# A change to a kernel

A Trainium2 kernel in Tile for eight cores. Each change is traced through the code before it is run; then its result is given, and at the end why.

## The inputs

From the reference program:

~~~python
D_MODEL = 1024
BATCH = 1
SEQ = 512
DEPTH = 2
CHUNK = 64
Q_BLOCK = 128
N_MEM = 256
HEAD_DIM = 64
EPS = 1e-6
A_HEADS = D_MODEL // (2 * HEAD_DIM)
IDX_HEADS = 8
IDX_DIM = 64
TOPK_MAX = 256
B_VDIM = 2 * HEAD_DIM
B_HEADS = D_MODEL // (2 * B_VDIM)
C_HEADS = D_MODEL // HEAD_DIM
C_BAND = 9
REL_CLIP = 256
T5_BUCKETS = 32
T5_MAX_DIST = 128
T5_HEADS = A_HEADS + B_HEADS
M_HEADS = 4
M_DIM = 128
D_FF = 2816
kernel_name = 'hybrid_chunk_causal_encoder'
~~~

The reference program's inputs, by name, type and shape, before any split over the cores:

~~~text
x: bfloat16 [1, 512, 1024]
mem: bfloat16 [1, 256, 1024]
t5_bias: bfloat16 [32, 12]
l0_ffn1_norm: bfloat16 [1024]
l0_ffn1_wg: bfloat16 [1024, 2816]
l0_ffn1_wu: bfloat16 [1024, 2816]
l0_ffn1_wd: bfloat16 [2816, 1024]
l0_mix_norm: bfloat16 [1024]
l0_w_in: bfloat16 [1024, 3656]
l0_a_q_norm: bfloat16 [64]
l0_a_k_norm: bfloat16 [64]
l0_idx_k_norm: bfloat16 [64]
l0_b_q_norm: bfloat16 [64]
l0_b_k_norm: bfloat16 [64]
l0_b_lq1: bfloat16 [64]
l0_b_lk1: bfloat16 [64]
l0_b_lq2: bfloat16 [64]
l0_b_lk2: bfloat16 [64]
l0_b_subln: bfloat16 [128]
l0_w_out: bfloat16 [1024, 1024]
l0_mem_norm: bfloat16 [1024]
l0_mem_src_norm: bfloat16 [1024]
l0_mem_wq: bfloat16 [1024, 512]
l0_mem_wkv: bfloat16 [1024, 1024]
l0_mem_q_norm: bfloat16 [128]
l0_mem_k_norm: bfloat16 [128]
l0_mem_wo: bfloat16 [512, 1024]
l0_ffn2_norm: bfloat16 [1024]
l0_ffn2_wg: bfloat16 [1024, 2816]
l0_ffn2_wu: bfloat16 [1024, 2816]
l0_ffn2_wd: bfloat16 [2816, 1024]
l1_ffn1_norm: bfloat16 [1024]
l1_ffn1_wg: bfloat16 [1024, 2816]
l1_ffn1_wu: bfloat16 [1024, 2816]
l1_ffn1_wd: bfloat16 [2816, 1024]
l1_mix_norm: bfloat16 [1024]
l1_w_in: bfloat16 [1024, 3072]
l1_c_q_norm: bfloat16 [64]
l1_c_k_norm: bfloat16 [64]
l1_c_rel_bias: bfloat16 [513, 16]
l1_w_out: bfloat16 [1024, 1024]
l1_mem_norm: bfloat16 [1024]
l1_mem_src_norm: bfloat16 [1024]
l1_mem_wq: bfloat16 [1024, 512]
l1_mem_wkv: bfloat16 [1024, 1024]
l1_mem_q_norm: bfloat16 [128]
l1_mem_k_norm: bfloat16 [128]
l1_mem_wo: bfloat16 [512, 1024]
l1_ffn2_norm: bfloat16 [1024]
l1_ffn2_wg: bfloat16 [1024, 2816]
l1_ffn2_wu: bfloat16 [1024, 2816]
l1_ffn2_wd: bfloat16 [2816, 1024]
~~~

## The kernel

This version passes the check below. Parts that the changes do not touch are left out, as marked.

~~~python
import math
from contextlib import ExitStack
import ml_dtypes
import numpy as np
import concourse.bass as bass
from concourse import mybir
BF = mybir.dt.bfloat16
F32 = mybir.dt.float32
ACT = mybir.ActivationFunctionType
ALU = mybir.AluOpType
AX = mybir.AxisListType
ALL8 = ("core_a", "core_b", "hbm")
GROUPS = [list(range(8))]
NEG = -1.0e30
EPS = 1e-6
T = 32
SYNC = mybir.DependencyInfo(mybir.DependencyClass.Sync, mybir.DependencyReason.DATA)
NOSYNC = mybir.DependencyInfo(mybir.DependencyClass.NoSync, mybir.DependencyReason.DATA)
I32 = mybir.dt.int32
FF = 352
MT = [(0, 128), (128, 128), (256, 96)]
LAMBDA_INIT = 0.8 - 0.6 * math.exp(0.0)
def input_shard_spec():
    spec = {"mem": (None, "hbm", None)}
    for L in range(2):
        for f in ("ffn1", "ffn2"):
            spec["l%d_%s_wg" % (L, f)] = (None, ALL8)
            spec["l%d_%s_wu" % (L, f)] = (None, ALL8)
            spec["l%d_%s_wd" % (L, f)] = (ALL8, None)
    spec["l1_w_out"] = (ALL8, None)
    spec["l1_c_rel_bias"] = (None, ALL8)
    return spec
def _bucket(rel):
    n = abs(rel)
    v = n if n < 8 else min(15, 8 + int(math.floor(math.log(n / 8) / math.log(16) * 8 + 1e-6)))
    return v + (16 if rel < 0 else 0)
def _consts():
    onehot = np.zeros((32, 640), np.float32)
    for j in range(640):
        onehot[_bucket(511 - j), j] = 1.0
    core = np.zeros((8, 1280), np.float32)
    for c in range(8):
        core[c, 0] = c % 2
        core[c, 1] = 1 - c % 2
        core[c, 512:768] = np.where(np.arange(256) < 64 * (c // 2 + 1), 0.0, NEG)
        core[c, 768:1280] = np.where(np.arange(512) < 64 * (c // 2 + 5), 0.0, NEG)
    return onehot.astype(ml_dtypes.bfloat16), core
NORMS = ["l0_ffn1_norm", "l0_mix_norm", "l0_mem_norm", "l0_ffn2_norm", "l1_ffn1_norm", "l1_mix_norm",
         "l1_mem_norm", "l1_ffn2_norm", "l0_mem_src_norm", "l1_mem_src_norm"]
HEADG = [("a", "l0_a_q_norm", "l0_a_k_norm"), ("idx", "l0_idx_k_norm", "l0_idx_k_norm"),
# ... lines 51 to 54 left out
class K:
    def __init__(self, tc, ins, outs):
        self.tc, self.nc, self.ins, self.out = tc, tc.nc, ins, outs[0]
        self.es = ExitStack()
        e = self.es.enter_context
        self.cst = e(tc.tile_pool(name="cst", bufs=1))
        self.wf = e(tc.tile_pool(name="wf", bufs=2))
        self.w1 = e(tc.tile_pool(name="w1", bufs=1))
        self.big = e(tc.tile_pool(name="big", bufs=1))
        self.wk = e(tc.tile_pool(name="wk", bufs=2))
        self.sm = e(tc.tile_pool(name="sm", bufs=4))
        self.dr = e(tc.tile_pool(name="dr", bufs=1, space=bass.MemoryType.DRAM))
        self.pa = e(tc.tile_pool(name="pa", bufs=4, space=bass.MemoryType.PSUM))
        self.pb = e(tc.tile_pool(name="pb", bufs=2, space=bass.MemoryType.PSUM))
# ... lines 69 to 72 left out
    def acc(self, dt=F32, n=512):
        return self.pa.tile([128, n], dt, name="acc")
    def sacc(self, dt=F32, n=512):
        return self.pb.tile([128, n], dt, name="sacc")
    def pacc(self):
        return self.pb.tile([128, 512], F32, name="pacc")
    def setup(self):
        nc, ins, cst = self.nc, self.ins, self.cst
        x_sb = self.wk.tile([64, 1024], BF, name="x_sb", tag="p", bufs=3)
        self.pid = nc.sync.partition_id()
        for h in range(2):
            nc.sync.dma_start(out=x_sb[T * h:T * h + T, :], in_=ins["x"][0, bass.ds(self.pid * T + 256 * h, T), :])
        g0r = cst.tile([8, 128], BF, name="g0r")
        nc.sync.dma_start(out=g0r[:], in_=ins["l0_ffn1_norm"][:].rearrange("(k p) -> k p", p=128))
        self.memb = self.big.tile([128, 1024], BF, name="memb", tag="act1")
        self.wf0 = self.load_ffn("l0_ffn1", down=False)
        nc.sync.dma_start(out=self.memb[:], in_=ins["mem"][0])
        self.idf = cst.tile([128, 128], F32, name="idf")
        nc.gpsimd.memset(self.idf[:], 0.0)
        nc.gpsimd.affine_select(out=self.idf[:], in_=self.idf[:], compare_op=ALU.not_equal, fill=1.0, base=0,
                                pattern=[[-1, 128]], channel_multiplier=1)
        self.idb = cst.tile([128, 128], BF, name="idb")
        nc.vector.tensor_copy(self.idb[:], self.idf[:])
        self.J = cst.tile([128, 128], BF, name="J")
        nc.gpsimd.memset(self.J[:], 0.0)
        nc.gpsimd.affine_select(out=self.J[:], in_=self.J[:], compare_op=ALU.not_equal, fill=1.0, base=-127,
                                pattern=[[1, 128]], channel_multiplier=1)
        self.ones = cst.tile([128, 128], F32, name="ones")
        nc.vector.memset(self.ones[:], 1.0)
        self.bd64 = cst.tile([128, 128], F32, name="bd64")
# ... lines 103 to 105 left out
        self.epst = cst.tile([128, 1], F32, name="epst")
        nc.vector.memset(self.epst[:], EPS)
        nc.scalar.preload_act_table_set("natural_log_exp_and_others")
        self.epsq = cst.tile([128, 1], F32, name="epsq")
        nc.vector.memset(self.epsq[:], EPS * EPS)
        self.c80 = cst.tile([128, 1], F32, name="c80")
        nc.vector.memset(self.c80[:], 80.0)
        self.onese = cst.tile([128, 128], F32, name="onese")
# ... lines 114 to 116 left out
        g0 = cst.tile([128, 8], F32, name="g0")
        nc.vector.tensor_copy(g0[:], gp[:])
        self.gn = {"l0_ffn1_norm": g0[:]}
        self.hT = [cst.tile([128, 8, T], F32, name="hT%d" % h) for h in range(2)]
        xp = self.sacc(BF, 512)
        for k in range(8):
            nc.tensor.transpose(xp[:, 64 * k:64 * k + 64], x_sb[:, 128 * k:128 * k + 128], self.idb[0:64, 0:64])
        xv = xp[:].rearrange("p (k t) -> p k t", t=64)
        for h in range(2):
            nc.vector.tensor_copy(self.hT[h][:], xv[:, :, T * h:T * h + T])
    def setup2(self):
        nc, ins, cst = self.nc, self.ins, self.cst
        onehot_np, core_np = _consts()
        gall = cst.tile([128, 128], BF, name="gall")
        nc.vector.memset(gall[:], 0.0)
        self.load_mem_kv(0)
        self.load_mem_kv(1)
        for i, n in enumerate(NORMS):
            self.ld(nc.sync, gall[8 * i:8 * i + 8, :], ins[n][:].rearrange("(k p) -> k p", p=128))
        for i, (_, a, b) in enumerate(HEADG):
            r = 80 + i
            if b is None:
                self.ld(nc.gpsimd, gall[r:r + 1, :], ins[a][:].unsqueeze(0))
            else:
                self.ld(nc.gpsimd, gall[r:r + 1, 0:64], ins[a][:].unsqueeze(0))
                self.ld(nc.gpsimd, gall[r:r + 1, 64:128], ins[b][:].unsqueeze(0))
        gp = self.sacc(BF, 128)
        nc.tensor.transpose(gp[:], gall[:], self.idb[:])
        self.g = cst.tile([128, 128], F32, name="g")
        nc.vector.tensor_copy(self.g[:], gp[:])
        self.gcol = {n: self.g[:, 80 + i:81 + i] for i, (n, _, _) in enumerate(HEADG)}
        self.gn = {n: self.g[:, 8 * i:8 * i + 8] for i, n in enumerate(NORMS)}
        for n, s in (("bq", 0.125), ("cq", 0.125), ("mq0", 128 ** -0.5), ("mq1", 128 ** -0.5), ("subln", 1.0 - LAMBDA_INIT)):
            nc.vector.tensor_scalar_mul(self.gcol[n], self.gcol[n], s)
        nc.vector.tensor_scalar_mul(self.gcol["a"][0:64], self.gcol["a"][0:64], 0.125)
        core_d = nc.inline_tensor(core_np, name="core_np")
        oh_d = nc.inline_tensor(onehot_np, name="onehot_np")
        cc = cst.tile([128, 2], F32, name="cc")
        self.ld(nc.sync, cc[:], core_d[bass.ds(self.pid, 1), 0:2].to_broadcast([128, 2]))
        self.par, self.npar = cc[:, 0:1], cc[:, 1:2]
        self.pen = cst.tile([32, 768], F32, name="pen")
        self.ld(nc.sync, self.pen[:], core_d[bass.ds(self.pid, 1), 512:1280].to_broadcast([32, 768]))
        self.fold = cst.tile([128, 32], F32, name="fold")
        self.E = cst.tile([32, 4, 128], BF, name="E")
        nc.vector.memset(self.E[:], 0.0)
        for d in range(4):
            c = slice(32 * d, 32 * d + 32)
            nc.vector.tensor_copy(self.fold[c], self.idf[c, c])
            nc.vector.tensor_copy(self.E[:, d, c], self.idf[0:32, 0:32])
        self.oh = cst.tile([32, 640], BF, name="oh")
        self.ld(nc.sync, self.oh[:], oh_d[:, :])
        mg = cst.tile([128, 10], F32, name="mg")
        nc.vector.memset(mg[:], 0.0)
        self.mg = {}
        for i, (n, src, lo, hi) in enumerate((("aq", "a", 0, 64), ("bq0", "bq", 0, 64), ("bq1", "bq", 64, 128),
                                              ("cq0", "cq", 0, 64), ("cq1", "cq", 64, 128))):
            nc.vector.tensor_copy(mg[lo:hi, i:i + 1], self.gcol[src][lo:hi])
            self.mg[n] = mg[:, i:i + 1]
        nc.vector.tensor_mul(mg[:, 5:6], self.gcol["subln"], self.npar)
        nc.vector.tensor_mul(mg[:, 6:7], self.gcol["subln"], self.par)
        self.mg["sub_np"], self.mg["sub_p"] = mg[:, 5:6], mg[:, 6:7]
    def ld(self, eng, out, in_):
        d = eng.dma_start(out=out, in_=in_)
        if self.gate is not None:
            self.tc.add_manual_dep(d.ins, self.gate.ins.name, SYNC, reason="paced load")
        return d
    def load_ffn(self, p, down=True):
        nc, ins = self.nc, self.ins
        wg = self.wf.tile([128, 8, FF], BF, name="wg")
        wu = self.wf.tile([128, 8, FF], BF, name="wu")
        wd = self.wf.tile([128, 3, 1024], BF, name="wd")
        self.ld(self.nc.sync, wg[:], ins[p + "_wg"][:, :].rearrange("(k p) c -> p k c", p=128))
        self.ld(self.nc.sync, wu[:], ins[p + "_wu"][:, :].rearrange("(k p) c -> p k c", p=128))
        if down:
            self.load_down(p, wd)
        return wg, wu, wd
    def load_down(self, p, wd):
        w = self.ins[p + "_wd"]
        self.ld(self.nc.sync, wd[:, 0:2, :], w[0:256, :].rearrange("(k p) c -> p k c", p=128))
        self.ld(self.nc.sync, wd[0:96, 2, :], w[256:352, :])
    def wtile(self, name, shape, tag=None):
        return self.w1.tile(shape, BF, name=name, tag=tag or name)
    def colload(self, dst, w, start, n):
        self.ld(self.nc.sync, dst, w[:, bass.ds(start, n)].rearrange("(k p) c -> p k c", p=128))
    def load_mem_kv(self, L):
        if L == 0:
            self.wkv = self.wtile("wkv", [128, 2, 8, 256], "wo")
        t = self.wkv[:, L]
        w = self.ins["l%d_mem_wkv" % L]
        j = self.pid // 2
        self.colload(t[:, :, 0:128], w, j * 128, 128)
        self.colload(t[:, :, 128:256], w, j * 128 + 512, 128)
        return t
    def load_mem(self, L):
        wq = self.wtile("wq%d" % L, [128, 8, 512], "wq")
        wo = self.wtile("wo%d" % L, [128, 4, 1024], "wo")
        self.ld(self.nc.sync, wq[:], self.ins["l%d_mem_wq" % L][:, :].rearrange("(k p) c -> p k c", p=128))
        self.ld(self.nc.sync, wo[:], self.ins["l%d_mem_wo" % L][:, :].rearrange("(k p) c -> p k c", p=128))
        return wq, wo
    def load_mix0(self):
        w, pid, nc = self.ins["l0_w_in"], self.pid, self.nc
        j = pid // 2
        wa = self.wtile("wa", [128, 8, 128])
        self.colload(wa[:, :, 0:64], w, pid * 64, 64)
        self.colload(wa[:, :, 64:128], w, pid * 64 + 512, 64)
        wbq = self.wtile("wbq", [128, 8, 128])
        self.colload(wbq[:], w, j * 128 + 2120, 128)
        wbk = self.wtile("wbk", [128, 8, 128])
        self.colload(wbk[:], w, j * 128 + 2632, 128)
        wv = self.wtile("wv", [128, 8, 128])
        self.colload(wv[:], w, j * 128 + 3144, 128)
        wi = self.wtile("wi", [128, 8, 584])
        self.ld(self.nc.sync, wi[:], w[:, 1536:2120].rearrange("(k p) c -> p k c", p=128))
        wik = self.wtile("wik", [128, 8, 128])
        self.colload(wik[:, :, 64:128], w, pid * 64 + 1024, 64)
        wo = self.ins["l0_w_out"]
        woa = self.wtile("woa", [128, 1024])
        self.ld(self.nc.sync, woa[0:64, :], wo[bass.ds(pid * 64, 64), :])
        self.ld(self.nc.sync, woa[64:128, :], wo[bass.ds(pid * 64, 64), :])
        wob = self.wtile("wob", [128, 1024])
        self.ld(self.nc.sync, wob[:], wo[bass.ds(j * 128 + 512, 128), :])
        return wa, wbq, wbk, wv, wi, wik, woa, wob
    def load_mix1(self):
        w, pid, nc = self.ins["l1_w_in"], self.pid, self.nc
        wq = self.wtile("wcq", [128, 8, 128], "wa")
        wk = self.wtile("wck", [128, 8, 128], "wbq")
        wv = self.wtile("wcv", [128, 8, 128], "wbk")
        for i, t in enumerate((wq, wk, wv)):
            self.colload(t[:], w, pid * 128 + 1024 * i, 128)
        woc = self.wtile("woc", [128, 1024], "woa")
        self.ld(self.nc.sync, woc[:], self.ins["l1_w_out"][:, :])
        return wq, wk, wv, woc
    def toeplitz(self, rows, n, name, row):
        nc = self.nc
        t = self.wk.tile([128, n], BF, name=name, tag="ptS") if n > 512 else self.cst.tile([128, n], BF, name=name)
        if n > 512:
            nc.vector.memset(t[:, 512:n], NEG)
        src = rows[row:row + 1, 0:640]
        ap = bass.AP(src.tensor, src.offset, [[1, 128], [1, 512]])
        nc.gpsimd.dma_start(out=t[:, 0:512], in_=ap)
        nc.vector.memset(t[64:128, 448:512], NEG)
        return t
    def biases(self):
        nc, pid = self.nc, self.pid
        t5c = self.cst.tile([32, 2], BF, name="t5c")
        self.ld(nc.sync, t5c[:, 0:1], self.ins["t5_bias"][:, bass.ds(pid, 1)])
        self.ld(nc.sync, t5c[:, 1:2], self.ins["t5_bias"][:, bass.ds(pid // 2 + 8, 1)])
        r0 = self.wk.tile([2, 640], BF, name="r0", tag="p", bufs=3)
        ps = self.sacc()
        nc.tensor.matmul(ps[0:2, :], t5c[:], self.oh[:, 0:512], start=True, stop=True)
        ps2 = self.sacc()
        nc.tensor.matmul(ps2[0:2, 0:128], t5c[:], self.oh[:, 512:640], start=True, stop=True)
        nc.scalar.copy(r0[:, 0:512], ps[0:2, :])
        nc.scalar.copy(r0[:, 512:640], ps2[0:2, 0:128])
        d0 = self.dr.tile([2, 640], BF, name="d0")
        nc.gpsimd.dma_start(out=d0[:, :], in_=r0[:])
        self.biasA = self.toeplitz(d0, 512, "biasA", 0)
        biasB = self.toeplitz(d0, 640, "biasB", 1)
        self.bX = self.cst.tile([128, 256], BF, name="bX")
        self.bY = self.cst.tile([128, 512], BF, name="bY")
        tmp = self.wk.tile([128, 512], F32, name="tf", tag="tf")
        nc.vector.tensor_scalar_mul(tmp[:, 0:256], biasB[:, 384:640], self.npar)
        nc.vector.scalar_tensor_tensor(out=self.bX[:], in0=biasB[:, 256:512], scalar=self.par, in1=tmp[:, 0:256],
                                       op0=ALU.mult, op1=ALU.add)
        tmp = self.wk.tile([128, 512], F32, name="tf", tag="tf")
        nc.vector.tensor_scalar_mul(tmp[:], biasB[:, 0:512], self.npar)
        nc.vector.scalar_tensor_tensor(out=self.bY[:], in0=biasB[:, 128:640], scalar=self.par, in1=tmp[:],
                                       op0=ALU.mult, op1=ALU.add)
        rbt = self.cst.tile([128, 4, 2], BF, name="rbt")
        self.ld(nc.sync, rbt[:], self.ins["l1_c_rel_bias"][1:513, :].rearrange("(b p) h -> p b h", p=128))
        pr = self.sacc()
        for m in range(3):
            nc.tensor.matmul(pr[0:2, 128 * m:128 * m + 128], rbt[:, 3 - m, :], self.J[:], start=True, stop=True)
        r1 = self.wk.tile([2, 640], BF, name="r1", tag="p", bufs=3)
        nc.vector.memset(r1[:], 0.0)
        nc.vector.tensor_copy(r1[:, 255:639], pr[0:2, 0:384])
        nc.vector.tensor_copy(r1[:, 0:255], pr[0:2, 0:1].to_broadcast([2, 255]))
        d1 = self.dr.tile([2, 640], BF, name="d1")
        nc.gpsimd.dma_start(out=d1[:, :], in_=r1[:])
        self.biasC = [self.toeplitz(d1, 512, "biasC%d" % i, i) for i in range(2)]
    def lam(self):
        nc, ins = self.nc, self.ins
        lt = self.cst.tile([128, 4, 64], BF, name="lt")
        for i, n in enumerate(("lq1", "lk1", "lq2", "lk2")):
            self.ld(nc.sync, lt[:, i, :], ins["l0_b_" + n][:].unsqueeze(0).to_broadcast([128, 64]))
        pr = self.cst.tile([128, 2, 64], F32, name="lpr")
        nc.vector.tensor_mul(pr[:], lt[:, 0:4:2, :], lt[:, 1:4:2, :])
        s = self.cst.tile([128, 2], F32, name="lsum")
        nc.vector.reduce_sum(s[:], pr[:], axis=AX.X)
        e = self.cst.tile([128, 2], F32, name="lexp")
        nc.scalar.activation(e[:], s[:], ACT.Exp)
        self.nlam = self.cst.tile([128, 1], F32, name="nlam")
        nc.vector.tensor_scalar(out=self.nlam[:], in0=e[:, 0:1], scalar1=e[:, 1:2], scalar2=LAMBDA_INIT,
                                op0=ALU.subtract, op1=ALU.add)
        nc.vector.tensor_scalar_mul(self.nlam[:], self.nlam[:], -1.0)
    def rstd(self, out, ms, scale, bias):
        self.nc.scalar.activation(out, ms, ACT.Ln, scale=scale, bias=bias)
        self.nc.scalar.activation(out, out, ACT.Exp, scale=-0.5)
    def sumsq_own(self, h):
        hT = self.hT[h]
        sq = self.wk.tile([128, 8, T], F32, name="sqo", tag="tf")
        self.nc.scalar.activation(sq[:], hT[:], ACT.Square)
        sk = self.sm.tile([128, T], F32, name="sk%d" % h)
        self.nc.vector.reduce_sum(sk[:], sq[:].rearrange("p k t -> p t k"), axis=AX.X)
        return sk
    def gained(self, gname, h):
        hg = self.wk.tile([128, 8, T], F32, name="hg")
        self.nc.vector.tensor_tensor(out=hg[:], in0=self.hT[h][:],
                                     in1=self.gn[gname].unsqueeze(2).to_broadcast([128, 8, T]), op=ALU.mult)
        return hg
    def norm_own(self, gname, h):
        nc = self.nc
        sk = self.sumsq_own(h)
        ps = self.sacc(n=T)
        nc.tensor.matmul(ps[:], self.ones[:], sk[:], start=True, stop=True)
        hg = self.gained(gname, h)
        r = self.sm.tile([128, T], F32, name="ms")
        self.rstd(r[:], ps[:], 1.0 / 1024, self.epst[:])
        nc.vector.tensor_tensor(out=hg[:], in0=hg[:], in1=r[:].unsqueeze(1).to_broadcast([128, 8, T]), op=ALU.mult)
        mine = self.new_mine(h)
        nc.scalar.copy(mine[:, 0], hg[:])
        nc.vector.tensor_sub(mine[:, 1], hg[:], mine[:, 0])
        return mine
    def new_mine(self, h):
        return self.wk.tile([128, 2, 8, T], BF, name="mine%d" % h)
    def allgather(self, mine, h):
        every = self.big.tile([128, 8, 2, 8, T], BF, name="every%d" % h)
        ev = every[:].rearrange("p r a k t -> p r (a k t)")
        with self.tc.collective(replica_groups=GROUPS, shared_outs=[ev], sems=1, stream="ag%d" % h) as cc:
            (recv,) = cc.sems
            n = cc.remote_dma_broadcast_einops(ev, mine[:].rearrange("p a k t -> p (a k t)"), remote_sem=recv,
                                               repeat="R p f -> S p R f")
            cc.wait_inc(recv, n, acquire=[ev])
        return every
    def reduce_start(self, part, h):
        red = self.big.tile([128, 8 * T], F32, name="red%d" % h)
        pv = part[:].rearrange("p s k t -> p (s k t)")
        with self.tc.collective(replica_groups=GROUPS, shared_outs=[red[:]], shared_ins=[pv], sems=1, stream="rs%d" % h) as cc:
            (recv,) = cc.sems
            n = cc.remote_dma_broadcast_einops(red[:], pv, remote_sem=recv, reduce="R p (S f) -> S p f", op=ALU.add)
            cc.wait_inc(recv, n, acquire=[red[:]], acquire_for_writing=[pv])
        self.red[h] = red
    def reduce_end(self, h):
        hv = self.hT[h][:].rearrange("p k t -> p (k t)")
        self.nc.vector.tensor_add(hv, hv, self.red[h][:])
    def reduce_into_h(self, part, h):
        self.reduce_start(part, h)
        self.reduce_end(h)
    def split(self, hi, lo, src):
        self.nc.scalar.copy(hi, src)
        self.nc.vector.tensor_sub(lo, src, hi)
    def evac(self, part, kd, ps, scale=None):
        dst = part[:, :, kd, :]
        src = ps[:].rearrange("p (s t) -> p s t", t=T)
        self.flip ^= 1
        if self.flip:
            if scale is None:
                self.nc.scalar.copy(dst, src)
            else:
                self.nc.scalar.mul(dst, src, scale)
        else:
            if scale is None:
                self.nc.vector.tensor_copy(dst, src)
            else:
                self.nc.vector.tensor_scalar_mul(dst, src, scale)
    def new_part(self, h):
        return self.big.tile([128, 8, 8, T], F32, name="part%d" % h)
    def hook(self, hooks, key, mm):
        for k, fn in hooks:
            if k == key:
                self.gate = mm
                fn()
                self.gate = None
    def load(self, *fns):
        self.gate = self.last_mm
        for fn in fns:
            fn()
        self.gate = None
    def ffn(self, every, w, h, hooks):
        nc = self.nc
        wg, wu, wd = w
        N = 8 * T
        act = self.big.tile([128, 3, 2, N], BF, name="act%d" % h)
        for m, (o, M) in enumerate(MT):
            pg, pu = self.acc(n=N), self.acc(n=N)
            for ps, wt in ((pg, wg), (pu, wu)):
                for k in range(8):
                    for a in range(2):
                        self.last_mm = nc.tensor.matmul(ps[0:M, :], wt[:, k, o:o + M], every[:, :, a, k, :],
                                                        start=k + a == 0, stop=k + a == 8)
                        if k + a == 0 and ps is pg and (h, m) in hooks:
                            self.load(*hooks[h, m])
            s = self.wk.tile([128, N], F32, name="silu")
            nc.scalar.activation(s[0:M], pg[0:M], ACT.Relu, bias=self.c80[0:M])
            nc.scalar.activation(s[0:M], s[0:M], ACT.Exp, scale=-1.0, bias=self.c80[0:M])
            nc.scalar.activation(s[0:M], s[0:M], ACT.Identity, bias=self.ones[0:M, 0:1])
            nc.vector.reciprocal(s[0:M], s[0:M])
            nc.vector.tensor_mul(s[0:M], s[0:M], pg[0:M])
            nc.vector.tensor_mul(s[0:M], s[0:M], pu[0:M])
            self.split(act[0:M, m, 0, :], act[0:M, m, 1, :], s[0:M])
            yield 4.2, 0, 0
        part = self.new_part(h)
        for kd in range(8):
            pd = self.acc(n=N)
            for m, (o, M) in enumerate(MT):
                for a in range(2):
                    self.last_mm = nc.tensor.matmul(pd[:], wd[0:M, m, 128 * kd:128 * kd + 128], act[0:M, m, a, :],
                                                    start=m + a == 0, stop=m + a == 3)
            self.evac(part, kd, pd, 0.5)
            if kd % 2 and kd < 7:
                yield 1.6, 0, 0
        self.reduce_start(part, h)
        yield 1.6, 7.5, 1
    def proj(self, w, every):
        ps = self.acc(n=8 * T)
        for k in range(8):
            for a in range(2):
                self.last_mm = self.nc.tensor.matmul(ps[:], w[:, k], every[:, :, a, k, :], start=k + a == 0, stop=k + a == 8)
        return ps
    def token_major(self, v, lo, n, vt, c0=0):
        pt = self.pacc()
        for i in range(2):
            self.nc.tensor.transpose(pt[:, 128 * i:128 * i + 128], vt[:, 128 * i:128 * i + 128], self.idf[:])
        self.nc.vector.tensor_copy(v[:, :, lo:lo + n], pt[:, 0:256].rearrange("p (i c) -> p i c", i=2)[:, :, c0:c0 + n])
    def head_rstd(self, ps, ones, hd, n):
        nc = self.nc
        sq = self.wk.tile([128, 256], F32, name="hsq", tag="tf")
        nc.scalar.activation(sq[:, 0:n], ps[:, 0:n], ACT.Square)
        pm = self.sacc()
        nc.tensor.matmul(pm[:, 0:n], ones[:], sq[:, 0:n], start=True, stop=True)
        r = self.wk.tile([128, 256], F32, name="hr", tag="silu")
        self.rstd(r[:, 0:n], pm[:, 0:n], 1.0 / hd, self.epst[:])
        return r
    def scaled(self, out, ps, g, r):
        self.nc.vector.scalar_tensor_tensor(out=out, in0=ps, scalar=g, in1=r, op0=ALU.mult, op1=ALU.mult)
    def softmax(self, L, n, extra=None):
        nc = self.nc
        nmx = self.sm.tile([128, 1], F32, name="nmx")
        nc.vector.reduce_max(nmx[:], L[:, 0:n], axis=AX.X, negate=True)
        p = self.wk.tile([128, 512], F32, name="p", bufs=3)
        s = self.sm.tile([128, 1], F32, name="ssum")
        nc.scalar.activation(p[:, 0:n], L[:, 0:n], ACT.Exp, bias=nmx[:], accum_out=s[:])
        rs = self.sm.tile([128, 1], F32, name="rs")
        nc.vector.reciprocal(rs[:], s[:])
        return p, rs
    def pv(self, p, n, v, out, first=True):
        nc = self.nc
        nt = n // 128
        pt = self.pacc()
        for j in range(nt):
            nc.tensor.transpose(pt[:, 128 * j:128 * j + 128], p[:, 128 * j:128 * j + 128], self.idf[:])
        ptS = self.wk.tile([128, 512], F32, name="ptS")
        self.flip ^= 1
        (nc.scalar.copy if self.flip else nc.vector.tensor_copy)(ptS[:, 0:n], pt[:, 0:n])
        for j in range(nt):
            nc.tensor.matmul(out, ptS[:, 128 * j:128 * j + 128], v(j), start=j == 0, stop=j == nt - 1)
    def qk(self, L, q, ks, n):
        for i in range((n + 255) // 256):
            e = min(n, 256 * i + 256)
            self.nc.tensor.matmul(L[:, 256 * i:e], q, ks[i][:, 0:e - 256 * i], start=False, stop=e == n)
    def mix0(self, h, mine, every, w):
        nc, big, st = self.nc, self.big, self.mx
        wa, wbq, wbk, wv, wi, wik, woa, wob = w
        N = 8 * T
        nk = N * (h + 1)
        def buf(name, shape=(128, 256), dt=F32, tag=None):
            t = big.tile(list(shape), dt, name="%s%d" % (name, h), tag="%s%d" % (tag or name, h))
            st[name, h] = t
            return t
        ikn, vt, aq, ak, bk, vbt = [buf(n) for n in ("ikn", "vt", "aq", "ak", "bk", "vbt")]
        nc.vector.memset(ak[64:128], 0.0)
        if h == 0:
            nc.scalar.copy(wik[:, :, 0:64], wi[:, :, 512:576])
        pik = self.proj(wik, every)
        r = self.head_rstd(pik, self.bd64, 64, N)
        for d in range(2):
            self.scaled(ikn[64 * d:64 * d + 64], pik[0:64], self.gcol["idx"][0:64], r[0:64])
        nc.scalar.copy(vt[:], pik[:])
        yield 2.2, 0, 0
        piq = self.acc(n=4 * T)
        for q in range(4):
            for k in range(8):
                for a in range(2):
                    nc.tensor.matmul(piq[:, T * q:T * q + T], wi[:, k, 128 * q:128 * q + 128], mine[:, a, k, :],
                                     start=k + a == 0, stop=k + a == 8)
        bd = buf("bd", (128, 4, 2 * T))
# ... lines 503 to 506 left out
        for d in range(4):
            for k in range(8):
                for a in range(2):
                    nc.tensor.matmul(piw[T * d:T * d + T, :], mine[:, a, k, :], wi[:, k, 576:584],
                                     start=k + a == 0, stop=k + a == 8, tile_position=(0, T * d))
        iw = self.sm.tile([128, 2], F32, name="iw")
# ... lines 513 to 515 left out
        for j in range(2):
# ... lines 517 to 521 left out
            rl = self.wk.tile([128, 512], F32, name="rl", tag="tf")
# ... lines 523 to 525 left out
        nc.vector.tensor_add(work[:], psc[0:T, 0:nk], self.pen[:, 256 * h:256 * h + nk])
        yield 6.0, 0, 0
        pk = self.proj(wbk, every)
        r = self.head_rstd(pk, self.bd64, 64, N)
        self.scaled(bk[:], pk[:], self.gcol["bk"], r[:])
        yield 2.2, 0, 0
        pq = self.proj(wbq, every)
        r = self.head_rstd(pq, self.bd64, 64, N)
        bqs = []
        t0, t1 = ((0, 1), (1, 0))[h]
        for m in range(2):
            f = self.wk.tile([128, 256], F32, name="bqf", tag="tf")
            self.scaled(f[:], pq[:], self.mg["bq%d" % m], r[:])
            sel = buf("bq%d" % m, (128, 128))
            nc.vector.tensor_scalar_mul(sel[:], f[:, 128 * t0:128 * t0 + 128], self.npar)
            nc.vector.scalar_tensor_tensor(out=sel[:], in0=f[:, 128 * t1:128 * t1 + 128], scalar=self.par, in1=sel[:],
                                           op0=ALU.mult, op1=ALU.add)
            bqs.append(sel)
        yield 2.2, 0, 0
        pv = self.proj(wv, every)
        nc.scalar.copy(vbt[:], pv[:])
        yield 2.2, 0, 0
        pqk = self.proj(wa, every)
        r = self.head_rstd(pqk, self.bd64, 64, N)
        self.scaled(aq[:], pqk[:], self.mg["aq"], r[:])
        self.scaled(ak[0:64], pqk[64:128], self.gcol["a"][64:128], r[64:128])
        if h == 1:
            self.load(lambda: self.put("f1", self.load_ffn("l1_ffn1")))
        v = buf("v", (128, 2, 192))
        self.token_major(v, 64, 128, vbt)
        self.token_major(v, 0, 64, vt, 64)
        yield 3.0, 0, 0
        for _ in range(16):
            m8 = self.sm.tile([T, 8], F32, name="m8")
            nc.vector.max(m8[:], work[:])
            nc.vector.match_replace(out=work[:], in_to_replace=m8[:], in_values=work[:], imm_value=-3.0e38)
        msk = buf("msk", (T, nk), BF, tag="red")
        nc.vector.tensor_scalar(out=msk[:], in0=work[:], scalar1=-2.0e38, scalar2=NEG, op0=ALU.is_gt, op1=ALU.mult)
        every_m = buf("every_m", (T, 8, nk), BF)
        with self.tc.collective(replica_groups=GROUPS, shared_outs=[every_m[:]], sems=1, stream="m") as cc:
            (recv,) = cc.sems
            n = cc.remote_dma_broadcast_einops(every_m[:], msk[:], remote_sem=recv, repeat="R p f -> S p R f")
            cc.wait_inc(recv, n, acquire=[every_m[:]])
        oB = buf("oB", (128, 2, 256), BF)
        n, bias = ((256, self.bX), (512, self.bY))[h]
        vv = [st["v", i] for i in range(h + 1)]
        for m in range(2):
            L = self.acc()
            nc.tensor.matmul(L[:, 0:n], self.J[:], bias[:, 0:n], start=True, stop=False)
            self.qk(L, bqs[m][:], [st["bk", i] for i in range(h + 1)], n)
            p, rs = self.softmax(L, n)
            po = self.sacc(n=128)
            self.pv(p, n, lambda j: vv[j // 2][:, j % 2, 64:192], po[:])
            if m == 0:
                on = self.wk.tile([128, 128], F32, name="on")
                nc.vector.tensor_scalar_mul(on[:], po[:], rs[:])
            else:
                c1 = self.sm.tile([128, 1], F32, name="c1")
                nc.vector.tensor_mul(c1[:], rs[:], self.nlam[:])
                nc.vector.scalar_tensor_tensor(out=on[:], in0=po[:], scalar=c1[:], in1=on[:], op0=ALU.mult, op1=ALU.add)
        sq = self.wk.tile([128, 128], F32, name="osq", tag="ot")
        ss = self.sm.tile([128, 1], F32, name="oss")
        nc.scalar.activation(sq[:], on[:], ACT.Square, accum_out=ss[:])
        rr = self.sm.tile([128, 1], F32, name="orr")
        self.rstd(rr[:], ss[:], 1.0 / 128, self.epst[:])
        nc.vector.tensor_scalar_mul(on[:], on[:], rr[:])
        pt = self.sacc(n=128)
        nc.tensor.transpose(pt[:], on[:], self.idf[:])
        for t, g in ((t0, "sub_np"), (t1, "sub_p")):
            ot = self.wk.tile([128, 128], F32, name="ot")
            nc.vector.tensor_scalar_mul(ot[:], pt[:], self.mg[g])
            self.split(oB[:, 0, 128 * t:128 * t + 128], oB[:, 1, 128 * t:128 * t + 128], ot[:])
        yield 4.0 + 4 * h, (10, 16)[h], 1
        oA = buf("oA", (128, 256), BF)
        for il in range(2):
            n = 128 * (2 * h + il + 1)
            L = self.acc()
            nc.tensor.matmul(L[:, 0:n], self.J[:], self.biasA[:, 512 - n:512], start=True, stop=False)
            if n > 128:
                for d in range(4):
                    nc.tensor.matmul(L[:, 0:n], self.E[:, d, :], every_m[:, 4 * il + d, 0:n], start=False, stop=False)
            self.qk(L, aq[:, 128 * il:128 * il + 128], [st["ak", i] for i in range(h + 1)], n)
            p, rs = self.softmax(L, n)
            po = self.sacc(n=64)
            self.pv(p, n, lambda j: vv[j // 2][:, j % 2, 0:64], po[:])
            on = self.wk.tile([128, 64], F32, name="ona")
            nc.vector.tensor_scalar_mul(on[:], po[:], rs[:])
# ... lines 613 to 615 left out
            hi = self.wk.tile([64, 128], BF, name="hiA")
            nc.scalar.copy(oA[0:64, sl], pt[0:64, :])
            nc.vector.tensor_sub(hi[:], pt[0:64, :], oA[0:64, sl])
            nc.scalar.copy(oA[64:128, sl], hi[:])
        yield 4.0 + 4 * h, 1, 0
        part = self.new_part(h)
        for kd in range(8):
            ps = self.acc(n=N)
            cs = slice(128 * kd, 128 * kd + 128)
            nc.tensor.matmul(ps[:], wob[:, cs], oB[:, 0, :], start=True, stop=False)
            nc.tensor.matmul(ps[:], wob[:, cs], oB[:, 1, :], start=False, stop=False)
            nc.tensor.matmul(ps[:], woa[:, cs], oA[:], start=False, stop=True)
            self.evac(part, kd, ps)
        self.reduce_start(part, h)
        yield 3.2, 7.5, 1
    def mix1(self, h, every, w):
        nc, big, st = self.nc, self.big, self.mx
        wq, wk, wv, woc = w
        N = 8 * T
        cq = [big.tile([128, 256], F32, name="%s%d" % (("aq", "ak")[m], h)) for m in range(2)]
        ck = big.tile([128, 256], F32, name="bk%d" % h)
        vbt = big.tile([128, 256], F32, name="vbt%d" % h)
        v = big.tile([128, 2, 192], F32, name="v%d" % h)
        st["ck", h], st["cv", h] = ck, v
        pk = self.proj(wk, every)
        r = self.head_rstd(pk, self.bd64, 64, N)
        self.scaled(ck[:], pk[:], self.gcol["ck"], r[:])
        yield 2.2, 0, 0
        pq = self.proj(wq, every)
        r = self.head_rstd(pq, self.bd64, 64, N)
        for m in range(2):
            self.scaled(cq[m][:], pq[:], self.mg["cq%d" % m], r[:])
        yield 2.2, 0, 0
        pv = self.proj(wv, every)
        nc.scalar.copy(vbt[:], pv[:])
        self.token_major(v, 0, 128, vbt)
        yield 2.5, 0.5, 0
        vv = [st["cv", i] for i in range(h + 1)]
        oC = big.tile([128, 2, 256], BF, name="oB%d" % h)
        for il in range(2):
            n = 128 * (2 * h + il + 1)
            on = self.wk.tile([128, 128], F32, name="on")
            for m in range(2):
                L = self.acc()
                nc.tensor.matmul(L[:, 0:n], self.J[:], self.biasC[m][:, 512 - n:512], start=True, stop=False)
                self.qk(L, cq[m][:, 128 * il:128 * il + 128], [st["ck", i] for i in range(h + 1)], n)
                p, rs = self.softmax(L, n)
                po = self.sacc(n=64)
                self.pv(p, n, lambda j: vv[j // 2][:, j % 2, 64 * m:64 * m + 64], po[:])
                nc.vector.tensor_scalar_mul(on[:, 64 * m:64 * m + 64], po[:], rs[:])
            pt = self.sacc(n=128)
            nc.tensor.transpose(pt[:], on[:], self.idf[:])
            sl = slice(128 * il, 128 * il + 128)
            self.split(oC[:, 0, sl], oC[:, 1, sl], pt[:])
            yield 3.0 + 3 * h, 1, 0
        part = self.new_part(h)
        for kd in range(8):
            ps = self.acc(n=N)
            cs = slice(128 * kd, 128 * kd + 128)
            nc.tensor.matmul(ps[:], woc[:, cs], oC[:, 0, :], start=True, stop=False)
            nc.tensor.matmul(ps[:], woc[:, cs], oC[:, 1, :], start=False, stop=True)
            self.evac(part, kd, ps)
        self.reduce_start(part, h)
        yield 2.1, 7.5, 1
    def mem_kv(self, wkv):
        nc, big = self.nc, self.big
        mb = self.memb
        sq = self.big.tile([128, 1024], F32, name="msq", tag="part1")
        ss = self.sm.tile([128, 1], F32, name="oss")
        nc.scalar.activation(sq[:], mb[:], ACT.Square, accum_out=ss[:])
        rr = self.sm.tile([128, 1], F32, name="orr")
        self.rstd(rr[:], ss[:], 1.0 / 1024, self.epst[:])
        nc.vector.tensor_scalar_mul(sq[:], mb[:], rr[:])
        minekv = big.tile([128, 2, 256], F32, name="minekv", tag="every_m0")
        xmb = big.tile([128, 2, 2, 8, 128], BF, name="xm", tag="every_m1")
        xms = [xmb[:, L] for L in range(2)]
        for half in range(2):
            pt = self.sacc()
            for j in range(4):
                k = 4 * half + j
                nc.tensor.transpose(pt[:, 128 * j:128 * j + 128], sq[:, 128 * k:128 * k + 128], self.idf[:])
            ks = slice(4 * half, 4 * half + 4)
            for L in range(2):
                t = self.wk.tile([128, 4, 128], F32, name="xmt", tag="tf")
                nc.vector.tensor_tensor(out=t[:], in0=pt[:].rearrange("p (k t) -> p k t", k=4),
                                        in1=self.gn["l%d_mem_src_norm" % L][:, ks].unsqueeze(2).to_broadcast([128, 4, 128]), op=ALU.mult)
                self.split(xms[L][:, 0, ks, :], xms[L][:, 1, ks, :], t[:])
        for L in range(2):
            xm = xms[L]
            pk = self.acc(n=128)
            pvv = self.acc(n=128)
            for k in range(8):
                for a in range(2):
                    nc.tensor.matmul(pk[:], wkv[L][:, k, 0:128], xm[:, a, k, :], start=k + a == 0, stop=k + a == 8)
            for k in range(8):
                for a in range(2):
                    nc.tensor.matmul(pvv[:], xm[:, a, k, :], wkv[L][:, k, 128:256], start=k + a == 0, stop=k + a == 8)
            r = self.head_rstd(pk, self.ones, 128, 128)
            nc.vector.scalar_tensor_tensor(out=minekv[:, L, 0:128], in0=pk[:], scalar=self.gcol["mk%d" % L], in1=r[:, 0:128],
                                           op0=ALU.mult, op1=ALU.mult)
            nc.scalar.copy(minekv[:, L, 128:256], pvv[:])
        self.kv = self.cst.tile([128, 8, 2, 256], F32, name="kv")
        kvv = self.kv[:].rearrange("p r l c -> p r (l c)")
        with self.tc.collective(replica_groups=GROUPS, shared_outs=[kvv], sems=1, stream="m") as cc:
            (recv,) = cc.sems
            n = cc.remote_dma_broadcast_einops(kvv, minekv[:].rearrange("p l c -> p (l c)"), remote_sem=recv,
                                               repeat="R p f -> S p R f")
            cc.wait_inc(recv, n, acquire=[kvv])
    def mem_attn(self, L, w, h):
        nc = self.nc
        wq, wo = w
        N = 4 * T
        self.reduce_end(h)
        hg = self.gained("l%d_mem_norm" % L, h)
        mine = self.new_mine(h)
        self.split(mine[:, 0], mine[:, 1], hg[:])
        sk = self.sumsq_own(h)
        pq = self.acc(n=N)
        for i in range(4):
            for k in range(8):
                for a in range(2):
                    nc.tensor.matmul(pq[:, T * i:T * i + T], wq[:, k, 128 * i:128 * i + 128], mine[:, a, k, :],
                                     start=k + a == 0, stop=k + a == 8)
        sq = self.wk.tile([128, 256], F32, name="hsq", tag="tf")
        nc.scalar.activation(sq[:, 0:N], pq[:], ACT.Square)
        pm = self.sacc(n=N)
        nc.tensor.matmul(pm[:], self.ones[:], sq[:, 0:N], start=True, stop=False)
        nc.tensor.matmul(pm[:], self.onese[:], sk[:].unsqueeze(1).to_broadcast([128, 4, T]), start=False, stop=True)
        r = self.wk.tile([128, 256], F32, name="hr", tag="silu")
        self.rstd(r[:, 0:N], pm[:], 1.0 / 128, self.epsq[:])
        qn = self.big.tile([128, N], F32, name="qn%d" % h, tag="bq0%d" % h)
        self.scaled(qn[:], pq[:], self.gcol["mq%d" % L], r[:, 0:N])
        yield 2.3, 6.0, 1
        lg = self.acc(n=256)
        for i in range(4):
            nc.tensor.matmul(lg[T * i:T * i + T, :], qn[:, T * i:T * i + T], self.kv[:, 2 * i:2 * i + 2, L, 0:128],
                             start=True, stop=True, tile_position=(0, T * i))
        nmx = self.sm.tile([128, 1], F32, name="nmx")
        nc.vector.reduce_max(nmx[:], lg[:], axis=AX.X, negate=True)
        p = self.big.tile([128, 256], F32, name="mp%d" % h, tag="bd%d" % h)
        ssum = self.sm.tile([128, 1], F32, name="ssum")
        nc.scalar.activation(p[:], lg[:], ACT.Exp, bias=nmx[:], accum_out=ssum[:])
        rs = self.sm.tile([128, 1], F32, name="rs")
        nc.vector.reciprocal(rs[:], ssum[:])
        nc.vector.tensor_scalar_mul(p[:], p[:], rs[:])
        yield 1.7, 2.5, 1
        pt = self.pacc()
        for j in range(2):
            nc.tensor.transpose(pt[:, 128 * j:128 * j + 128], p[:, 128 * j:128 * j + 128], self.idf[:])
        ptS = self.wk.tile([128, 512], F32, name="ptS")
# ... lines 766 to 772 left out
        oM = self.big.tile([128, 2, N], BF, name="oM%d" % h, tag="bq1%d" % h)
        self.split(oM[:, 0], oM[:, 1], po[:])
        yield 2.5, 1.5, 1
        py = self.acc(n=8 * T)
        for kd in range(8):
# ... lines 778 to 782 left out
        nc.vector.tensor_add(hv, hv, py[:])
        yield 1.8, 1.5, 1
    def finish(self, h):
        nc = self.nc
        hb = self.wk.tile([128, 8 * T], BF, name="hb", tag="hg")
        nc.vector.tensor_copy(hb[:], self.hT[h][:].rearrange("p k t -> p (k t)"))
        pt = self.sacc(BF, 256)
        for k in range(8):
            q, c = k // 2, 128 * (k % 2)
            nc.tensor.transpose(pt[T * q:T * q + T, c:c + 128], hb[:, T * k:T * k + T], self.idb[:], tile_position=(0, T * q))
        ob = self.wk.tile([128, 256], BF, name="ob", tag="on")
        nc.scalar.copy(ob[:], pt[:])
        oall = self.big.tile([128, 8, 256], BF, name="oall%d" % h, tag="every%d" % h)
        with self.tc.collective(replica_groups=GROUPS, shared_outs=[oall[:]], sems=1, stream="ag%d" % h) as cc:
            (recv,) = cc.sems
            n = cc.remote_dma_broadcast_einops(oall[:], ob[:], remote_sem=recv, repeat="R p f -> S p R f")
            cc.wait_inc(recv, n, acquire=[oall[:]])
        dst = self.out[0].rearrange("(a r t) (q f) -> a q t r f", a=2, t=T, q=4)[h]
        for q in range(4):
            (nc.sync if q % 2 else nc.scalar).dma_start(out=dst[q], in_=oall[T * q:T * q + T])
    def put(self, name, value):
        self.W[name] = value
    def half_program(self, h, ev):
        W = self.W
        hooks = {(0, 0): [lambda: self.load_down("l0_ffn1", self.wf0[2]),
                          lambda: self.put("m0", self.load_mix0()),
                          lambda: self.put("f2", self.load_ffn("l0_ffn2"))],
                 (1, 1): [lambda: self.put("mem0", self.load_mem(0))]}
        for L in range(2):
            yield from self.ffn(ev, self.wf0 if L == 0 else W["f1"], h, hooks)
            self.reduce_end(h)
            mine = self.norm_own("l%d_mix_norm" % L, h)
            ev = self.allgather(mine, h)
            yield 0.2, 9.0, 0
            if L == 0:
                yield from self.mix0(h, mine, ev, W["m0"])
            else:
                yield from self.mix1(h, ev, W["m1"])
            yield from self.mem_attn(L, W["mem%d" % L], h)
            ev = self.allgather(self.norm_own("l%d_ffn2_norm" % L, h), h)
            yield 0.2, 8.0, 0
            hooks = {(1, 0): [lambda: self.put("m1", self.load_mix1())],
                     (1, 1): [lambda: self.put("mem1", self.load_mem(1))]} if L == 0 else {}
            yield from self.ffn(ev, W["f2"], h, hooks)
            self.reduce_end(h)
            if L == 0:
                ev = self.allgather(self.norm_own("l1_ffn1_norm", h), h)
                hooks = {(1, 0): [lambda: self.put("f2", self.load_ffn("l1_ffn2"))]}
                yield 0.2, 9.0, 0
            else:
                self.finish(h)
                yield 0.5, 0, 0
    def run(self):
        self.W, self.mx = {}, {}
        self.setup()
        ev = [self.allgather(self.norm_own("l0_ffn1_norm", h), h) for h in range(2)]
        self.setup2()
        self.biases()
        self.lam()
        self.mem_kv([self.wkv[:, 0], self.wkv[:, 1]])
        now = 0.0
        live = {h: (0.0, 0, self.half_program(h, ev[h])) for h in range(2)}
        while live:
            now = max(now, min(r for r, _, _ in live.values()))
            h = min((k for k, v in live.items() if v[0] <= now), key=lambda k: (1 - live[k][1], k))
            g = live[h][2]
            try:
                pe, lat, short = next(g)
            except StopIteration:
                del live[h]
                continue
            now += pe
            live[h] = (now + lat, short, g)
def kernel(tc, ins, outs):
    k = K(tc, ins, outs)
    with k.es:
        k.run()
~~~

## The check

Each version is built for the chip and then run in the instruction-level simulator with its race detector on. The run must end, and the outputs must be finite and agree with the reference within bounds. A version can fail by a data race, a semaphore race, a deadlock, NaN or inf, wrong values, a read of memory that it has not written, or a refusal by the build. The simulator fills memory that was never written with NaN and refuses most reads of bytes that still belong to an earlier tile. Tile gives a tile its slot at its first write; tiles of one tag take their slots in the order in which the code first writes them, while other ready work may be reordered; a deadlock over slots is found when the kernel is built.

## Change 1, to the kernel above

~~~diff
--- before.py
+++ after.py
@@ -14,6 +14,7 @@
 NEG = -1.0e30
 EPS = 1e-6
 T = 32
+DEBUG = False
 SYNC = mybir.DependencyInfo(mybir.DependencyClass.Sync, mybir.DependencyReason.DATA)
 NOSYNC = mybir.DependencyInfo(mybir.DependencyClass.NoSync, mybir.DependencyReason.DATA)
 I32 = mybir.dt.int32
@@ -84,8 +85,8 @@
             nc.sync.dma_start(out=x_sb[T * h:T * h + T, :], in_=ins["x"][0, bass.ds(self.pid * T + 256 * h, T), :])
         g0r = cst.tile([8, 128], BF, name="g0r")
         nc.sync.dma_start(out=g0r[:], in_=ins["l0_ffn1_norm"][:].rearrange("(k p) -> k p", p=128))
-        self.memb = self.big.tile([128, 1024], BF, name="memb", tag="act1")
-        self.wf0 = self.load_ffn("l0_ffn1", down=False)
+        self.memb = self.w1.tile([128, 1024], BF, name="memb", tag="wq")
+        self.wf0 = self.load_ffn("l0_ffn1")
         nc.sync.dma_start(out=self.memb[:], in_=ins["mem"][0])
         self.idf = cst.tile([128, 128], F32, name="idf")
         nc.gpsimd.memset(self.idf[:], 0.0)
@@ -129,8 +130,6 @@
         onehot_np, core_np = _consts()
         gall = cst.tile([128, 128], BF, name="gall")
         nc.vector.memset(gall[:], 0.0)
-        self.load_mem_kv(0)
-        self.load_mem_kv(1)
         for i, n in enumerate(NORMS):
             self.ld(nc.sync, gall[8 * i:8 * i + 8, :], ins[n][:].rearrange("(k p) -> k p", p=128))
         for i, (_, a, b) in enumerate(HEADG):
@@ -426,7 +425,7 @@
             if kd % 2 and kd < 7:
                 yield 1.6, 0, 0
         self.reduce_start(part, h)
-        yield 1.6, 7.5, 1
+        yield 1.6, 9.0, 1
     def proj(self, w, every):
         ps = self.acc(n=8 * T)
         for k in range(8):
@@ -474,7 +473,7 @@
         for i in range((n + 255) // 256):
             e = min(n, 256 * i + 256)
             self.nc.tensor.matmul(L[:, 256 * i:e], q, ks[i][:, 0:e - 256 * i], start=False, stop=e == n)
-    def mix0(self, h, mine, every, w):
+    def mix0(self, h, mine, every, w, loads):
         nc, big, st = self.nc, self.big, self.mx
         wa, wbq, wbk, wv, wi, wik, woa, wob = w
         N = 8 * T
@@ -544,13 +543,12 @@
         yield 2.2, 0, 0
         pv = self.proj(wv, every)
         nc.scalar.copy(vbt[:], pv[:])
+        self.load(*loads)
         yield 2.2, 0, 0
         pqk = self.proj(wa, every)
         r = self.head_rstd(pqk, self.bd64, 64, N)
         self.scaled(aq[:], pqk[:], self.mg["aq"], r[:])
         self.scaled(ak[0:64], pqk[64:128], self.gcol["a"][64:128], r[64:128])
-        if h == 1:
-            self.load(lambda: self.put("f1", self.load_ffn("l1_ffn1")))
         v = buf("v", (128, 2, 192))
         self.token_major(v, 64, 128, vbt)
         self.token_major(v, 0, 64, vt, 64)
@@ -595,7 +593,12 @@
             ot = self.wk.tile([128, 128], F32, name="ot")
             nc.vector.tensor_scalar_mul(ot[:], pt[:], self.mg[g])
             self.split(oB[:, 0, 128 * t:128 * t + 128], oB[:, 1, 128 * t:128 * t + 128], ot[:])
-        yield 4.0 + 4 * h, (10, 16)[h], 1
+        yield 4.0 + 4 * h, 0, 0
+        if h == 0:
+            self.mem_kv([self.wkv[:, 0], self.wkv[:, 1]])
+            self.load(lambda: self.put("mem0", self.load_mem(0)))
+            yield 8.0, 0, 0
+        yield 0, (1, 10)[h], 1
         oA = buf("oA", (128, 256), BF)
         for il in range(2):
             n = 128 * (2 * h + il + 1)
@@ -627,7 +630,7 @@
             nc.tensor.matmul(ps[:], woa[:, cs], oA[:], start=False, stop=True)
             self.evac(part, kd, ps)
         self.reduce_start(part, h)
-        yield 3.2, 7.5, 1
+        yield 3.2, 9.0, 1
     def mix1(self, h, every, w):
         nc, big, st = self.nc, self.big, self.mx
         wq, wk, wv, woc = w
@@ -676,17 +679,18 @@
             nc.tensor.matmul(ps[:], woc[:, cs], oC[:, 1, :], start=False, stop=True)
             self.evac(part, kd, ps)
         self.reduce_start(part, h)
-        yield 2.1, 7.5, 1
+        yield 2.1, 9.0, 1
     def mem_kv(self, wkv):
         nc, big = self.nc, self.big
         mb = self.memb
-        sq = self.big.tile([128, 1024], F32, name="msq", tag="part1")
+        scr = self.big.tile([128, 2048], F32, name="scr", tag="part1")
+        sq = scr[:, 0:1024]
         ss = self.sm.tile([128, 1], F32, name="oss")
         nc.scalar.activation(sq[:], mb[:], ACT.Square, accum_out=ss[:])
         rr = self.sm.tile([128, 1], F32, name="orr")
         self.rstd(rr[:], ss[:], 1.0 / 1024, self.epst[:])
         nc.vector.tensor_scalar_mul(sq[:], mb[:], rr[:])
-        minekv = big.tile([128, 2, 256], F32, name="minekv", tag="every_m0")
+        minekv = scr[:, 1024:1536].rearrange("p (l c) -> p l c", l=2)
         xmb = big.tile([128, 2, 2, 8, 128], BF, name="xm", tag="every_m1")
         xms = [xmb[:, L] for L in range(2)]
         for half in range(2):
@@ -718,7 +722,7 @@
         kvv = self.kv[:].rearrange("p r l c -> p r (l c)")
         with self.tc.collective(replica_groups=GROUPS, shared_outs=[kvv], sems=1, stream="m") as cc:
             (recv,) = cc.sems
-            n = cc.remote_dma_broadcast_einops(kvv, minekv[:].rearrange("p l c -> p (l c)"), remote_sem=recv,
+            n = cc.remote_dma_broadcast_einops(kvv, scr[:, 1024:1536], remote_sem=recv,
                                                repeat="R p f -> S p R f")
             cc.wait_inc(recv, n, acquire=[kvv])
     def mem_attn(self, L, w, h):
@@ -804,23 +808,22 @@
         self.W[name] = value
     def half_program(self, h, ev):
         W = self.W
-        hooks = {(0, 0): [lambda: self.load_down("l0_ffn1", self.wf0[2]),
-                          lambda: self.put("m0", self.load_mix0()),
-                          lambda: self.put("f2", self.load_ffn("l0_ffn2"))],
-                 (1, 1): [lambda: self.put("mem0", self.load_mem(0))]}
+        hooks = {(0, 0): [lambda: self.put("m0", self.load_mix0())],
+                 (1, 1): [lambda: self.load_mem_kv(0), lambda: self.load_mem_kv(1)]}
         for L in range(2):
             yield from self.ffn(ev, self.wf0 if L == 0 else W["f1"], h, hooks)
             self.reduce_end(h)
             mine = self.norm_own("l%d_mix_norm" % L, h)
             ev = self.allgather(mine, h)
-            yield 0.2, 9.0, 0
+            yield 0.2, 7.0, 0
             if L == 0:
-                yield from self.mix0(h, mine, ev, W["m0"])
+                loads = [lambda: self.put("f%d" % (2 - h), self.load_ffn(("l0_ffn2", "l1_ffn1")[h]))]
+                yield from self.mix0(h, mine, ev, W["m0"], loads)
             else:
                 yield from self.mix1(h, ev, W["m1"])
             yield from self.mem_attn(L, W["mem%d" % L], h)
             ev = self.allgather(self.norm_own("l%d_ffn2_norm" % L, h), h)
-            yield 0.2, 8.0, 0
+            yield 0.2, 7.0, 0
             hooks = {(1, 0): [lambda: self.put("m1", self.load_mix1())],
                      (1, 1): [lambda: self.put("mem1", self.load_mem(1))]} if L == 0 else {}
             yield from self.ffn(ev, W["f2"], h, hooks)
@@ -828,7 +831,7 @@
             if L == 0:
                 ev = self.allgather(self.norm_own("l1_ffn1_norm", h), h)
                 hooks = {(1, 0): [lambda: self.put("f2", self.load_ffn("l1_ffn2"))]}
-                yield 0.2, 9.0, 0
+                yield 0.2, 7.0, 0
             else:
                 self.finish(h)
                 yield 0.5, 0, 0
@@ -839,9 +842,10 @@
         self.setup2()
         self.biases()
         self.lam()
-        self.mem_kv([self.wkv[:, 0], self.wkv[:, 1]])
         now = 0.0
         live = {h: (0.0, 0, self.half_program(h, ev[h])) for h in range(2)}
+        order = self.tc.manual_schedule(engines={mybir.EngineType.PE, mybir.EngineType.Pool})
+        self.es.enter_context(order)
         while live:
             now = max(now, min(r for r, _, _ in live.values()))
             h = min((k for k, v in live.items() if v[0] <= now), key=lambda k: (1 - live[k][1], k))
@@ -851,6 +855,8 @@
             except StopIteration:
                 del live[h]
                 continue
+            if DEBUG:
+                print("SEG %d %7.1f %5.1f %s" % (h, now, pe, g.gi_yieldfrom.__name__ if g.gi_yieldfrom else g.__name__))
             now += pe
             live[h] = (now + lat, short, g)
 def kernel(tc, ins, outs):
~~~

### Trace

1. The diff, hunk by hunk.
 - `DEBUG = False` and a print: no device work.
 - `setup`: `memb` moves from `big` tag `act1` to `w1` tag `wq`; `load_ffn("l0_ffn1")` now also loads `wd`.
 - `setup2` loses both `load_mem_kv` calls; they become hook (1,1) of the first ffn (`w1` tag `wo`).
 - The yield latencies change: 7.5 to 9.0, and 9.0 or 8.0 to 7.0; in `mix0` the `(10, 16)[h]` after the B attention becomes 0, and a new zero-cost yield carries `(1, 10)[h]`.
 - `mix0` gains `loads` after the `wv` projection. The l1_ffn1 load there goes. For h=0, `mem_kv` and `load_mem(0)` follow the B attention.
 - `mem_kv`: `sq` and `minekv` become parts of one tile `scr`, tag `part1`; the send reads `scr[:, 1024:1536]`.
 - `half_program`: new hooks; `load_ffn` moves into `loads`.
 - `run`: `mem_kv` is removed and `manual_schedule` is put on PE and Pool.

2. Sizes. `memb` is 1024*2 = 2048 B, inside `wq`'s 8*512*2 = 8192 B. `wkv` is 2*8*256*2 = 8192 B, as is `wo`. `scr` is 2048*4 = 8192 B; `part1` is 8*8*32*4 = 8192 B. `xm` and `every_m1` are 8192 B each. `every_m0` keeps its own 8*256*2 = 4096 B without `minekv`. No printed slot grows.

3. Does every dictionary entry and slot come in a workable order? With PE fixed to code order, a tile of a one-slot tag first written while the earlier tile of its tag still has later PE users would deadlock if PE work ahead of those users needs the new tile. The order follows from `run`.
 - h0: ffn 4.2, 8.4, 12.6, then 14.2, 15.8, 17.4, 19.0; ready at 28.0, short.
 - h1: m0 to 23.2, m1 to 27.4 (hook (1,1) sets `self.wkv`), m2 to 31.6.
 - h0: reduce_end, norm and gather to 31.8, ready at 38.8.
 - h1: 33.4, 35.0, 36.6, 38.2; its `reduce_start` is issued, ready at 47.2.
 - h0 `mix0`: 41.0, 47.0, 49.2. h1 gathers to 49.4, ready at 56.4.
 - h0: 51.6, 53.8 (`f2` put), 56.8. Both are ready with short 0, and k=0 wins. B attention to 60.8, then `mem_kv` and `load_mem(0)` to 68.8, then the zero-cost yield, ready at 69.8.

4. `self.wkv` is therefore assigned (by 27.4) before `self.mem_kv([self.wkv[:, 0], self.wkv[:, 1]])` (after 60.8). Both `load_mem_kv` calls write both 128-column parts of their L, so all 256 columns are filled by DMAs that the matmuls depend on.

5. Tag `part1`. Its earlier user is h1's first ffn `part`, whose last access is `reduce_start` at 38.2. That collective names `acquire_for_writing=[pv]`. `scr` is first written after 60.8, by the Square. The next `part1` is h1's `mix0` output, traced far later. The lives do not overlap in code order, so the suspected slot cycle is absent.

6. Tag `every_m1`. h1's first `mix0` segment starts at 68.8, after all of `mem_kv`; its `every_m1` comes after `xm`. Had h1 started earlier, `xm` could have waited on a tile read later by PE. The tie rule `(1 - live[k][1], k)` prevents it: both shorts are 0, so h0 keeps running through 56.8, 60.8 and 68.8.

7. Tags `wq` and `wo`. `memb` is read by the Square and by `tensor_scalar_mul(sq[:], mb[:], rr[:])`, both in `mem_kv`. `load_mem(0)` is the next line and first writes `wq0` and `wo0` there. `wkv`'s readers are the `pk` and `pvv` matmuls, also before it. The DMAs wait for the releases. The load's gate is an older projection matmul, because `mem_kv` does not set `last_mm`; that is earlier on PE, so it closes no cycle.

8. On to the later trips.
 - h1 `mix0` starts 71.0; h0 oA 75.0; h1 81.0; h0 part 84.2, ready at 93.2.
 - h1: 86.4, 88.6, 90.8 (`f1` put), 93.8.
 - h0 `mem_attn` at 93.8 finds `mem0`, put before 68.8.
 - h1 B ends at 104.1; its oA runs from 115.8 to 123.8.
 - h0 ffn2 runs from 123.8 with `f2`, ending 142.8. h1 part 146.0; h1 `mem_attn` from 155 finds `mem0`.
 - h0 L=1 ffn starts at 159 with `f1`.

9. `wf` has 2 slots: `wf0`, l0_ffn2, then l1_ffn1 at 90.8. Both halves finished with `wf0` by 38.2. l1_ffn2 is loaded by h1's L=1 ffn, after h0's l0_ffn2 use (142.8) and h1's own (begun at 188, ended at 217.1). h1's hooks put `m1` by 192.2 and `mem1` by 196.4. h0's `mix1` starts at 204.0 and its L=1 `mem_attn` at 232.2. h1's next ffn replaces `f2` at about 234.5, before h0's last ffn asks for it. No KeyError or stale weight appears. The lambda uses each generator's own `h`: `2 - h` gives f2 for 0 and f1 for 1.

10. Could h0's `mix1` overwrite `ak0`, `bk0` or `v0` while h1's `mix0` still needs them? h1's last reads are in its oA segment, traced at 115.8; `mix1` h0 writes from 204.0. That closes.

11. `scr` contents. `sq` covers columns 0 to 1023; its transposes read 128*k up to 1023. `minekv` is columns 1024 to 1535, viewed `(l c)` with l=2, c=256; L=0 and 1 each write 0:128 and 128:256. The send takes exactly those 512 columns, matching `kvv`'s 512 per rank. Columns 1536 to 2047 are never read. The views are SBUF fp32 with step 1, and the engines are unchanged.

12. `wd` of `wf0`: loads write chunks 0 and 1 on all rows and rows 0:96 of chunk 2; `wd[0:M, m, ...]` with M=96 reads only those. `gn`, `gcol`, `ones` and `idf` are filled in setup, before the moved `mem_kv`.

13. Collectives on stream "m" are now mask h0, kv, mask h1 on all eight cores, since the schedule in `run` does not depend on the core. kv's first consumer is h0 `mem_attn`'s second segment, after `cc.wait_inc(recv, n, acquire=[kvv])`. The send's source is read before the later `part1` writer may have the slot.

14. Under fixed PE and Pool order, does a PSUM tile live across a yield? In the printed segments each `acc`, `sacc` and `pacc` tile is evacuated before its yield. `mem_kv` uses two `acc` tiles per L, released by the `scaled`-style op and the copy. It is one segment, so h1 cannot cut in. Lines 503–525 and parts of `__init__`, `setup` and `mem_attn` are left out and support no claim. `manual_schedule` itself is not described by the Trainium skill; code order satisfies every printed dependency.

15. Weighing. No certain fault was found. The riskiest access is `scr` in the `part1` slot. It is closed by h1's `reduce_start` having been traced at 38.2, before `mem_kv`, and by `acquire_for_writing=[pv]`. `xm` in `every_m1` is closed by the tie rule. The residual risk is an unseen tile held across a segment, which would show as a deadlock at build. The forecast is a pass.

Verdict before the run: it passes the check (chance of passing: 79 in 100).

### Result

The version passed the check.

## Why change 1 passed

A near version deadlocked:

~~~text
concourse.bass_interp.DeadlockException: Deadlock detected!
Tile act1_567 (needed by I-609, InstTensorCopy from kernel.py::365) is waiting for a slot of tag 'act1' (without tag= or offset=, a tile's tag is its name) of pool 'big' (bufs=1); all of that tag's slots are held by memb_127.
Tile silu_693 (needed by I-694, InstActivation from kernel.py::409) is waiting for a slot of tag 'silu' (without tag= or offset=, a tile's tag is its name) of pool 'wk' (bufs=2); all of that tag's slots are held by silu_602, silu_650.
If the tiles on a line above must be live at the same time, raise bufs= for their tag or give some of them another tag.
[cut]
~~~

From that version to this one:

~~~diff
--- before.py
+++ after.py
@@ -86,5 +86,5 @@
         g0r = cst.tile([8, 128], BF, name="g0r")
         nc.sync.dma_start(out=g0r[:], in_=ins["l0_ffn1_norm"][:].rearrange("(k p) -> k p", p=128))
-        self.memb = self.big.tile([128, 1024], BF, name="memb", tag="act1")
+        self.memb = self.w1.tile([128, 1024], BF, name="memb", tag="wq")
         self.wf0 = self.load_ffn("l0_ffn1")
         nc.sync.dma_start(out=self.memb[:], in_=ins["mem"][0])
@@ -684,5 +684,6 @@
         nc, big = self.nc, self.big
         mb = self.memb
-        sq = self.big.tile([128, 1024], F32, name="msq", tag="part1")
+        scr = self.big.tile([128, 2048], F32, name="scr", tag="part1")
+        sq = scr[:, 0:1024]
         ss = self.sm.tile([128, 1], F32, name="oss")
         nc.scalar.activation(sq[:], mb[:], ACT.Square, accum_out=ss[:])
@@ -690,5 +691,5 @@
         self.rstd(rr[:], ss[:], 1.0 / 1024, self.epst[:])
         nc.vector.tensor_scalar_mul(sq[:], mb[:], rr[:])
-        minekv = big.tile([128, 2, 256], F32, name="minekv", tag="every_m0")
+        minekv = scr[:, 1024:1536].rearrange("p (l c) -> p l c", l=2)
         xmb = big.tile([128, 2, 2, 8, 128], BF, name="xm", tag="every_m1")
         xms = [xmb[:, L] for L in range(2)]
@@ -722,5 +723,5 @@
         with self.tc.collective(replica_groups=GROUPS, shared_outs=[kvv], sems=1, stream="m") as cc:
             (recv,) = cc.sems
-            n = cc.remote_dma_broadcast_einops(kvv, minekv[:].rearrange("p l c -> p (l c)"), remote_sem=recv,
+            n = cc.remote_dma_broadcast_einops(kvv, scr[:, 1024:1536], remote_sem=recv,
                                                repeat="R p f -> S p R f")
             cc.wait_inc(recv, n, acquire=[kvv])
~~~

The place most easily broken is the slot that holds `memb`. Change 1 moves its only readers, the `Square` and the `tensor_scalar_mul` in `mem_kv`, from before the loop in `run` to after h0's B attention. `memb` must therefore keep its slot through both halves' first `ffn`.

The near version kept `tag="act1"`, in a pool with one slot per tag. h1's first `ffn` writes `act1` in `split`. The message has `act1_567`, needed by I-609, waiting while `memb_127` holds the tag. The release cannot come first: `mem_kv` writes its scratch in `part1`, after h1's own `part1`. That tile is filled by down matmuls that read `act1`. The waits close a ring. The `silu` line is likely a consequence: `silu_602` and `silu_650` stay held because the blocked split still has to read them.

`self.memb = self.w1.tile([128, 1024], BF, name="memb", tag="wq")` breaks the ring. The next `wq` tile is `wq0` in `load_mem(0)`, called on the line after `mem_kv`, so no work that `mem_kv` needs waits for that slot. The repair also moves `minekv` out of `every_m0`, a tag that the printed part of the message does not name. By the code, `minekv` there would have waited for h0's oA matmuls, which read `every_m0` after `mem_kv`. The deciding rule comes from the message and the check: with one slot per tag, a later tile waits while the earlier tile holds the slot, and tiles of one tag are first written in code order.

The trace in hindsight. The forecast was right. Step 7 decided it: both readers of `memb` lie in `mem_kv`, and `wq0` is first written on the next line. Step 5 supplies the other half, since `scr` follows h1's first `part` in `part1`. The trace did not say what keeping `memb` in `act1` would have done. Recounted: 2048, 4096 and 8192 bytes, the segment times from 4.2 to 234.5, and columns 1024 to 1535. Two details are wrong, and neither bears on the verdict. Step 8's "h1 `mix0` starts 71.0" gives the end of that segment, which starts at 68.8 as step 6 says. Step 12 places `gcol` and the full `gn` in `setup`, but `setup2` fills them, still before `mem_kv`. The result settles, for this check, the doubts in step 14 about left-out lines and `manual_schedule`; step 3's premise that PE keeps code order was likewise taken from a name. The pass settles nothing about the chip.

To carry over. When a reader is moved later past other work, check that the tile it reads does not sit in a one-slot tag which that work must write first. If it does, a reader whose own scratch waits for that work closes a ring.
